# A change to a kernel

A Trainium2 kernel in Tile. Each change is traced through the code before it is run; then its result is given, and at the end why.

## The inputs

From the reference program:

~~~python
D_MODEL = 1024
BATCH = 1
SEQ = 512
DEPTH = 2
N_MIXERS = 2
N_META = 16
EXPAND = 2
E_POOL = EXPAND * D_MODEL
POOL_WINDOWS = (2, 4, 8, 16)
N_POOL_GROUPS = len(POOL_WINDOWS)
POOL_GROUP_DIM = E_POOL // N_POOL_GROUPS
E_HGRN = EXPAND * D_MODEL
HGRN_HEAD_DIM = 128
N_HGRN_HEADS = E_HGRN // HGRN_HEAD_DIM
CHUNK = 64
PAD_FRONT = (-N_META) % CHUNK
N_POOL_LAYERS = (DEPTH + 1) // 2
N_HGRN_LAYERS = DEPTH // 2
EPS = 1e-6
DEPTH_2 = 1
MLA_HEADS = 8
MLA_Q_RANK = 384
MLA_KV_RANK = 256
MLA_NOPE_DIM = 64
MLA_ROPE_DIM = 32
MLA_V_DIM = 64
MLA_QK_DIM = MLA_NOPE_DIM + MLA_ROPE_DIM
FOX_HEADS = 8
FOX_HEAD_DIM = 64
FOX_WIDTH = FOX_HEADS * FOX_HEAD_DIM
MIX_WIDTH = MLA_HEADS * MLA_V_DIM + FOX_WIDTH
ROPE_THETA = 10000.0
BLOCK_Q = 128
IN_SPLITS = (MLA_Q_RANK, MLA_KV_RANK, MLA_ROPE_DIM, FOX_WIDTH, FOX_WIDTH, FOX_WIDTH, FOX_HEADS)
IN_WIDTH = sum(IN_SPLITS)
PEER_HEADS = 8
N_KEYS = 128
N_EXPERTS = N_KEYS * N_KEYS
PEER_QDIM = 256
PEER_HALF = PEER_QDIM // 2
def setup_inputs(seed=0):
    out = dict(first_inputs(seed))
    for name, value in second_inputs(seed + 1).items():
        if name != "x":
            out[name + "_2"] = value
    return out
def setup_inputs(seed=0):
    import zlib
    import numpy as np
    out = dict(_drawn_inputs(seed))
    spreads = {}
    factors = {'b_ada_2': 5.865,
     'norm1_g_2': 8.0,
     'mla_qa_g_2': 8.0,
     'mla_kva_g_2': 8.0,
     'mla_q_g_2': 8.0,
     'mla_k_g_2': 8.0,
     'fox_q_g_2': 8.0,
     'fox_k_g_2': 8.0,
     'norm2_g_2': 6.728}
    for name, (base, spread) in spreads.items():
        noise = np.random.default_rng([zlib.crc32(name.encode()), seed]).standard_normal(out[name].shape)
        drawn = base * np.exp(spread * noise) if base else spread * noise
        out[name] = __import__('jax').numpy.asarray(drawn.astype(out[name].dtype))
    for name, factor in factors.items():
        out[name] = (out[name] * factor).astype(out[name].dtype)
    return out
~~~

## The kernel

This version passes the check below. Parts that the changes do not touch are left out, as marked.

~~~python
from contextlib import ExitStack
import numpy as np
import concourse.bass as bass
import concourse.tile as tile
from concourse import mybir
from concourse._compat import with_exitstack
F32 = mybir.dt.float32
F32R = mybir.dt.float32r
BF = mybir.dt.bfloat16
I32 = mybir.dt.int32
U32 = mybir.dt.uint32
AF = mybir.ActivationFunctionType
ALU = mybir.AluOpType
AX = mybir.AxisListType
PSUM = bass.MemoryType.PSUM
D = 1024
KD = D // 128
T = 512
NM = 16
TT = T + NM
# ... lines 21 to 26 stand in the diff
    norm_w0=8, norm_w1=8, pool_scale=16, lb0=16, lb1=16, o_norm=16, final_w=8, c=8,
    b_ada=48, g1=8, g2=8, qa_g=3, kva_g=2,
)
VOFF = {}
_o = 0
for _k, _n in VECS.items():
    VOFF[_k] = _o
    _o += _n
NVEC = _o
class K:
    pass
def pieces(n):
    return [(0, n - 256), (n - 256, n)]
def w_pools(s, ctx, raw, hl):
    if raw:
        s.wraw = ctx.enter_context(s.tc.tile_pool(name="wraw", reuse_waits="tile", bufs=raw))
    if hl:
        s.whl = ctx.enter_context(s.tc.tile_pool(name="whl", reuse_waits="tile", bufs=hl))
def fetch_w(s, src):
    raw = s.wraw.tile([128, 2048], F32, name="wraw")[:, :src.shape[-1]]
    s.nc.sync.dma_start(out=raw, in_=src)
    return raw
def split_w(s, raw, gran=1024):
    out = []
    for j in range(0, raw.shape[-1], gran):
        a = raw[:, j:j + gran]
        hi, lo = s.gran()
        s.nc.scalar.activation(hi[:, :gran], a, AF.Copy)
        split_lo(s, lo[:, :gran], a, hi[:, :gran])
        out.append((hi, lo))
    return out
def load_w(s, src, gran=1024):
    return split_w(s, fetch_w(s, src), gran)
def split_lo(s, lo, a, hi):
    s.nlo += 1
    eng = s.nc.gpsimd if s.lo_pool[s.nlo % len(s.lo_pool)] else s.nc.vector
    ins = eng.tensor_tensor(lo, a, hi.bitcast(F32), op=ALU.subtract)
    if eng is s.nc.gpsimd:
        s.last_pool = ins
def mm3(s, ps, wh, wl, xh, xl, start, stop):
    nc = s.nc
# ... lines 68 to 81 stand in the diff
        add_sq(s, acc, x[:, k, :], k, pool, tags[1 + k % (len(tags) - 1)], bufs)
    return acc
def token_chunks(n):
    out, t0 = [], 0
    if n % 128:
        out.append((0, n % 128))
        t0 = n % 128
    while t0 < n:
        out.append((t0, t0 + 128))
        t0 += 128
    return out
def bcast_rows(s, dst, r, chunks):
    nc = s.nc
    for g in range(0, len(chunks), 4):
        pb = s.ms.tile([128, 512], F32, name="ms")
        o = 0
        for c in range(g, min(g + 4, len(chunks))):
            a, b = chunks[c]
            nc.tensor.transpose(pb[:, o:o + b - a], r[:b - a, c:c + 1].to_broadcast([b - a, 128]), s.ident[:b - a, :b - a])
            o += b - a
        a0 = chunks[g][0]
        nc.scalar.activation(dst[:, a0:a0 + o], pb[:, :o], AF.Copy)
def rms_cols(s, acc, n, pool, nk=KD):
    nc = s.nc
    chunks = token_chunks(n)
    m = len(chunks)
    ps = s.ms.tile([128, 512], F32, name="ms")
    r = pool.tile([128, 8], F32, name="rms_r", bufs=1)
    nc.gpsimd.memset(r, 1.0)
    for c in reversed(range(m)):
        a, b = chunks[c]
        nc.tensor.matmul(ps[:b - a, c:c + 1], acc[:, a:b], s.ones[:, 0:1], start=True, stop=True)
    for c, (a, b) in enumerate(chunks):
        if c == 0 or c == 1 and chunks[0][1] < 128:
            w = 1 if b - a < 128 else m - c
# ... lines 117 to 125 stand in the diff
def split_k(s, hi, lo, x, col):
    s.nc.scalar.activation(hi, x, AF.Copy, scale=col)
    s.nc.vector.scalar_tensor_tensor(lo, x, col, hi.bitcast(F32), op0=ALU.mult, op1=ALU.subtract)
def mod_begin(s, p):
    nc = s.nc
    s.csil = p.tile([128, D], F32, name="csil")
    c = s.d["c_row"]
    nc.gpsimd.dma_start(out=s.csil, in_=bass.AP(tensor=c.tensor, offset=c.offset, ap=[[0, 128], [1, D]]))
    nc.scalar.activation(s.csil, s.csil, AF.Silu)
    s.mod_pool = p
def mod_part(s, j):
    nc = s.nc
    raw = s.mod_pool.tile([128, D], F32, name="mraw", bufs=2)
    nc.gpsimd.dma_start(out=raw, in_=s.d["w_ada"][j])
    return nc.vector.scalar_tensor_tensor(raw, raw, 1.0, s.csil, op0=ALU.mult, op1=ALU.mult, accum_out=s.mod[:, j:j + 1])
def mod_end(s):
    s.nc.vector.tensor_tensor(s.mod, s.mod, s.vec("b_ada"), op=ALU.add)
def rope_tables(s, p):
# ... lines 144 to 153 left out
    nc.vector.tensor_scalar(n, a, float(1.0 / (2.0 * np.pi)), magic, op0=ALU.mult, op1=ALU.add)
    nc.vector.tensor_scalar(n, n, magic, None, op0=ALU.subtract)
    c1 = 6.28125
    c2 = float(np.float32(np.round((2 * np.pi - c1) * 2.0 ** 21) / 2.0 ** 21))
    c3 = float(2 * np.pi - c1 - c2)
    for cc in (c1, c2, c3):
        nc.vector.scalar_tensor_tensor(a, n, -cc, a, op0=ALU.mult, op1=ALU.add)
    nc.vector.tensor_scalar(a, a, 3.1415925, -3.1415925, op0=ALU.min, op1=ALU.max)
    nc.scalar.activation(s.sin, a, AF.Sin)
    nc.scalar.activation(n, a, AF.Sin, scale=0.5)
    nc.vector.tensor_tensor(n, n, n, op=ALU.mult)
    nc.vector.tensor_scalar(s.cos, n, -2.0, 1.0, op0=ALU.mult, op1=ALU.add)
def hn_tiles(s, ctx):
    ph = ctx.enter_context(s.tc.tile_pool(name="hn", reuse_waits="tile", bufs=1))
    hi = ph.tile([128, KD, TT], F32R, name="hn_hi")
    lo = ph.tile([128, KD, TT], F32R, name="hn_lo")
    return hi, lo, ph.tile([128, TT], F32, name="R")
def pool_layer(s):
    nc, tc, h = s.nc, s.tc, s.h
    with ExitStack() as ctx:
        hctx = ExitStack()
# ... lines 175 to 184 stand in the diff
        sc = p.tile([128, 4, PADN + TT], F32, name="sc")
        for z in (sa, sb, sc):
            nc.gpsimd.memset(z[:, :, 0:PADN], 0.0)
        uh = p.tile([128, 4, TT], F32R, name="uh")
        ul = p.tile([128, 4, TT], F32R, name="ul")
        sg = p.tile([128, 4, TT], F32, name="sg")
        state = {}
        mi = iter(range(48))
        def mods(ins, n=1):
            with tc.issue_after(ins.ins):
                for _ in range(n):
                    j = next(mi, None) if hasattr(s, "csil") else None
                    if j is not None:
                        mod_part(s, j)
        def proj(src, evac):
            for j in range(2):
                w = pre.pop() if pre else load_w(s, src[j])
                for mm in range(2):
                    m = 2 * j + mm
                    for a, b in pieces(TT):
                        ps = s.pj.tile([128, 512], F32, name="pj")
                        for k in range(8):
                            wh, wl = w[k // 4]
                            c0 = (k % 4) * 256 + mm * 128
                            mm3(s, ps[:, :b - a], wh[:, c0:c0 + 128], wl[:, c0:c0 + 128], hi[:, k, a:b], lo[:, k, a:b], k == 0, k == 7)
                        ins = evac(m, a, b, ps[:, :b - a])
                    mods(ins)
        def v_stage(g):
            w = WINDOWS[g]
            def evac(m, a, b, ps):
                ins = nc.vector.tensor_tensor(sa[:, m, PADN + a:PADN + b], ps, R[:, a:b], op=ALU.mult)
                if b == TT:
                    ins = windows(m)
                return ins
            def windows(m):
                cur, nxt = sa, sb
                d = 1
                while d < w:
                    eng = nc.gpsimd if d >= 4 else nc.vector
                    eng.tensor_tensor(nxt[:, m, PADN:], cur[:, m, PADN:], cur[:, m, PADN - d:PADN - d + TT], op=ALU.add)
                    cur, nxt = nxt, (sc if nxt is sb else sb)
                    d *= 2
                nc.vector.tensor_tensor(cur[:, m, PADN:PADN + 16], cur[:, m, PADN:PADN + 16], s.corr[:, g * 16:(g + 1) * 16], op=ALU.mult)
                u = p.tile([128, TT], F32, name="u", bufs=2)
# ... lines 229 to 231 left out
            proj([s.d["pool_w_v"][2 * g + j] for j in range(2)], evac)
        def gate_stage(g):
            def evac(m, a, b, ps):
                x = p.tile([128, 272], F32, name="xg", bufs=2)[:, :b - a]
                ins = nc.vector.tensor_tensor(x, ps, R[:, a:b], op=ALU.mult)
# ... lines 237 to 239 left out
        def grp_stage(g):
            w = load_w(s, s.d["pool_w_grp"][g])
            yh = p.tile([128, 4, TT], F32R, name="yh", bufs=1)
            yl = p.tile([128, 4, TT], F32R, name="yl", bufs=1)
            for m in range(4):
                y = p.tile([128, TT], F32, name="y", bufs=2)
                for a, b in pieces(TT):
# ... lines 247 to 252 left out
                    nc.vector.scalar_tensor_tensor(y[:, a:b], ps[:, :b - a], s.vec("pool_scale")[:, f:f + 1], sg[:, m, a:b], op0=ALU.mult, op1=ALU.mult)
# ... lines 254 to 256 left out
        def out_stage(g):
            yh, yl = state.pop(g)
            srcs = [(j, s.d["pool_w_out"][2 * g + j]) for j in range(2)]
            if g < len(WINDOWS) - 1:
                out_proj(s, srcs, yh, yl, 0, pieces(TT))
# ... lines 262 to 264 left out
            s.hn = nhi, nlo, _ = hn_tiles(s, s.hctx)
            acc = p.tile([128, 272], F32, name="y", bufs=2)
            A, B = pieces(TT)
            def after(k, piece):
                if piece == 1:
                    x = h[:, k, A[0]:A[1]]
                    split_k(s, nhi[:, k, A[0]:A[1]], nlo[:, k, A[0]:A[1]], x, s.vec("norm_w1")[:, k:k + 1])
                    add_sq(s, acc, x, k, p, "u", 2)
            out_proj(s, srcs, yh, yl, 0, (A, B), by_piece=True, after=after)
            s.hn_r = rms_cols(s, acc, A[1] - A[0], s.const)
        G = len(WINDOWS)
        v_stage(0)
        pm = ctx.enter_context(tc.tile_pool(name="p1m", reuse_waits="tile", bufs=1, side="right"))
# ... lines 278 to 290 left out
def hgrn_layer(s):
    nc, tc, h = s.nc, s.tc, s.h
    with ExitStack() as ctx:
        hctx = s.hctx
        hi, lo, R = s.hn
        p = ctx.enter_context(tc.tile_pool(name="p2", reuse_waits="tile", bufs=1, side="right"))
        w2 = ctx.enter_context(tc.tile_pool(name="p2w", reuse_waits="tile", bufs=2, side="right"))
        A, B = pieces(TT)
        rr = {0: s.hn_r}
        xb = h[:, :, B[0]:B[1]]
        scaled_split(s, hi[:, :, B[0]:B[1]], lo[:, :, B[0]:B[1]], xb, s.vec("norm_w1"))
        acc = sum_sq(s, xb, B[1] - B[0], w2, ("k", "s1"), KD, 2)
        lb = p.tile([128, 6, 16], F32, name="lb")
        l0, l1 = s.vec("lb0"), s.vec("lb1")
# ... lines 305 to 308 left out
        nc.vector.tensor_tensor(lb[:, 3], lb[:, 1], lb[:, 2], op=ALU.add)
# ... lines 310 to 312 left out
        nc.vector.tensor_tensor(lb[:, 3], lb[:, 1], lb[:, 2], op=ALU.add)
        nc.vector.tensor_tensor(lb[:, 4], lb[:, 3], lb[:, 1], op=ALU.subtract)
        nc.vector.tensor_scalar(lb[:, 5], lb[:, 4], -1.0, 1.0, op0=ALU.mult, op1=ALU.add)
# ... lines 316 to 321 left out
        cmask = p.tile([128, TT], F32, name="cmask")
# ... lines 323 to 331 left out
        def proj(w, j, lo_t, after=None):
            res = []
            rng = [(NM, TT)] if lo_t else pieces(TT)
            for a, b in rng:
                ps = s.pj.tile([128, 512], F32, name="pj")
                for k in range(8):
                    wh, wl = w[k // 4]
                    c0 = (k % 4) * 256 + j * 128
                    mm3(s, ps[:, :b - a], wh[:, c0:c0 + 128], wl[:, c0:c0 + 128], hi[:, k, a:b], lo[:, k, a:b], k == 0, k == 7)
# ... lines 341 to 344 left out
        def evac(dst, off, pss):
            for a, b, ps in pss:
                nc.vector.tensor_tensor(dst[:, a - off:b - off], ps, R[:, a:b], op=ALU.mult)
        wq = {}
        def load(hd, c):
            wq[hd, c] = load_w(s, s.d["hgrn_w"][hd, c] if hd < HG else s.d["hgrn_w_out"][2 * (HG // 4 - 2) + c])
        def stage_a1(hd):
# ... lines 352 to 355 left out
            if hd == 0:
                def first():
                    bcast_rows(s, R[:, A[0]:A[1]], *rr[0])
                    rr[1] = rms_cols(s, acc, B[1] - B[0], p)
                after = [first, lambda: None, lambda: bcast_rows(s, R[:, B[0]:B[1]], *rr[1])]
            xf = p.tile([128, TT], F32, name="xf")
# ... lines 362 to 366 left out
            x["s1"] = w2.tile([128, TT], F32, name="s1")
            x["k"] = w2.tile([128, TT], F32, name="k")
# ... lines 369 to 371 left out
            sq = p.tile([128, T], F32, name="sq")
            nc.scalar.activation(sq, xq, AF.Sigmoid)
            nc.vector.scalar_tensor_tensor(x["q"], xq, oml[:, hd:hd + 1], sq, op0=ALU.mult, op1=ALU.mult)
            nc.vector.tensor_scalar(x["s1"], x["s1"], 2.0611536e-9, None, op0=ALU.max)
            st[hd] = x
        def stage_a2(hd):
# ... lines 378 to 380 left out
            xi = p.tile([128, TT], F32, name="xi")
# ... lines 382 to 392 left out
            sgm = p.tile([128, T], F32, name="sq")
            nc.scalar.activation(sgm, xg, AF.Sigmoid)
            nc.vector.scalar_tensor_tensor(x["sg"], xg, s.vec("o_norm")[:, hd:hd + 1], sgm, op0=ALU.mult, op1=ALU.mult)
        def blk(ap, B):
            return ap.rearrange("p (n b) -> p n b", b=B)
        def stage_b1(hd):
# ... lines 399 to 403 left out
            b = p.tile([128, TT], F32, name="b")
            nc.vector.tensor_tensor_scan(b, cmask, g, 0.0, op0=ALU.mult, op1=ALU.add)
# ... lines 406 to 440 left out
            Ke = p.tile([128, TT], F32, name="Ke")
# ... lines 442 to 464 left out
            for c in range(3):
                nc.vector.scalar_tensor_tensor(S[:, c + 1], S[:, c], eb[:, c * 128 + 127:c * 128 + 128], pS[:, (c + 1) * 128:(c + 2) * 128], op0=ALU.mult, op1=ALU.add)
# ... lines 467 to 487 left out
        def b2_start(hd):
# ... lines 489 to 499 left out
            nc.vector.tensor_scalar(ss, ss, 1.0 / 128, EPS, op0=ALU.mult, op1=ALU.add)
# ... lines 501 to 504 left out
        def b2_end(hd):
# ... lines 506 to 510 left out
            y = p.tile([128, T], F32, name="sq")
# ... lines 512 to 523 left out
        def out_tail(ks, a, b):
            yh, yl = ys[HG // 4 - 1]
            for j in range(2):
                for mm in range(4):
# ... lines 528 to 533 left out
                    nc.vector.tensor_tensor(h[:, m, NM + a:NM + b], h[:, m, NM + a:NM + b], ps, op=ALU.add)
# ... lines 535 to 556 left out
        for j in range(2):
            tails.append(load_w(s, s.d["hgrn_w_out"][2 * (HG // 4 - 1) + j]))
# ... lines 559 to 565 left out
        sq = [w2.tile([128, 2, T // 2], F32, name=n) for n in ("d", "d", "q", "q")]
        final_squares(s, *H0, [t[:, e] for t in sq for e in range(2)])
# ... lines 568 to 570 left out
def out_proj(s, srcs, yh, yl, off, rngs, pre=None, by_piece=False, after=None):
    nc = s.nc
    def piece(w, m, a, b):
# ... lines 574 to 578 left out
        nc.vector.tensor_tensor(s.h[:, m, off + a:off + b], s.h[:, m, off + a:off + b], ps[:, :b - a], op=ALU.add)
    if by_piece:
        ws = [(j, load_w(s, src)) for j, src in srcs]
# ... lines 582 to 587 left out
    for j, src in srcs:
        w = pre.pop() if pre else load_w(s, src)
# ... lines 590 to 596 left out
def attn_layer(s):
# ... lines 598 to 600 left out
    with ExitStack() as ctx:
        w_pools(s, ctx, 2, 3)
        p = ctx.enter_context(tc.tile_pool(name="p4", reuse_waits="tile", bufs=1))
        pa = s.slabs.enter_context(tc.tile_pool(name="p4a", reuse_waits="tile", bufs=1, side="right"))
        def slab(dt):
            return pa.tile([128, 2, T], dt, name="act", bufs=NSLAB)
        act = [slab(F32R) for _ in range(KD)]
        gf = pa.tile([128, 8], F32, name="gf")
        nc.vector.scalar_tensor_tensor(gf, sc1, 1.0, s.vec("g1"), op0=ALU.add, op1=ALU.mult)
        nc.vector.tensor_tensor(gf, gf, s.vec("final_w"), op=ALU.mult)
        def scales(half):
            o = half * 256
            bcast_rows(s, Rs[:, 1], s.fr[:, half, 1], [(o, o + 128), (o + 128, o + 256)])
            bcast_rows(s, Rs[:, 0], s.fr[:, half, 0], [(o, o + 128), (o + 128, o + 256)])
        def hmod(half):
            ts = slice(half * 256, half * 256 + 256)
            for k in range(KD):
# ... lines 618 to 620 left out
                nc.vector.scalar_tensor_tensor(act[k][:, 1, ts], tmp, sh1[:, k:k + 1], act[k][:, 0, ts].bitcast(F32), op0=ALU.add, op1=ALU.subtract)
# ... lines 622 to 626 left out
        gc = p.tile([128, 4], F32, name="gc")
        nc.gpsimd.dma_start(out=gc, in_=s.d["gcols"])
        b_f = rows[:, 64:72]
        sq_, sf_ = 96 ** -0.5, 0.125
        nc.vector.tensor_scalar(gc[0:64, 0:1], gc[0:64, 0:1], sq_, None, op0=ALU.mult)
        nc.vector.tensor_scalar(gc[0:64, 2:3], gc[0:64, 2:3], sf_, None, op0=ALU.mult)
# ... lines 633 to 648 left out
        def tm_proj(srcs, n, act, nk, per, tt=range(4)):
            pss = {t: s.pj.tile([128, 512], F32, name="pj") for t in tt}
            k = 0
            for src in srcs:
                for wh, wl in load_w(s, src, per * n):
                    for kk in range(per):
                        for t in tt:
# ... lines 656 to 661 left out
                            nc.tensor.matmul(o, al[:, ts], h_, start=False, stop=(k == nk - 1))
# ... lines 663 to 667 left out
        def inv_rms(ss, n, cols):
            nc.vector.tensor_scalar(ss, ss, 1.0 / n, EPS, op0=ALU.mult, op1=ALU.add)
            nc.gpsimd.tensor_tensor(ss, ss, s.mhalf[:, :cols], op=ALU.pow)
        def head_scale(raw, dh):
# ... lines 672 to 674 left out
            nc.vector.tensor_reduce(ss, nr[:, :, :dh], axis=AX.X, op=ALU.add)
# ... lines 676 to 678 left out
        def transposes(src, dh, t, dst, g):
            for half in range(2):
# ... lines 681 to 683 left out
                for e in range(2):
                    o = dst[2 * half + e][:dh, :, t * 128:(t + 1) * 128]
# ... lines 686 to 694 left out
        def fox_norm(raw, t, g, dst, last):
            nr = head_scale(raw, 64)
            if last is None:
# ... lines 698 to 700 left out
            transposes(nr, 65, t, dst, g)
        def mla_norm(raw, t, qk, dst, g):
            nr = head_scale(raw, 96)
            a, b = nr[:, :, 64:80], nr[:, :, 80:96]
            tab = [bc(rope[:, qk, j, t], [128, 8, 16], 1) for j in range(4)]
            rt = p.tile([128, 4, 8, 16], F32, name="rt")
            nc.vector.tensor_tensor(rt[:, 0], a, tab[0], op=ALU.mult)
            nc.gpsimd.tensor_tensor(rt[:, 1], b, tab[1], op=ALU.mult)
            nc.vector.tensor_tensor(rt[:, 2], b, tab[2], op=ALU.mult)
            nc.gpsimd.tensor_tensor(rt[:, 3], a, tab[3], op=ALU.mult)
            nc.vector.tensor_tensor(a, rt[:, 0], rt[:, 1], op=ALU.subtract)
            nc.vector.tensor_tensor(b, rt[:, 2], rt[:, 3], op=ALU.add)
            transposes(nr, 96, t, dst, g)
        def c_norm(craw, off, w, nt, gvec, dst):
            ss = p.tile([128, 4], F32, name="css", bufs=2)
            for t in range(4):
                sq = p.tile([128, 8, 96], F32, name="nrm", bufs=2)
                nc.scalar.activation(sq.rearrange("p a b -> p (a b)")[:, :w], craw[t][:, off:off + w], AF.Square, accum_out=ss[:, t:t + 1])
# ... lines 719 to 721 left out
            for f in range(nt):
# ... lines 723 to 725 left out
                nc.scalar.activation(dst[:, f, 0], pt, AF.Copy, scale=gvec[:, f:f + 1])
                nc.vector.scalar_tensor_tensor(dst[:, f, 1], pt, gvec[:, f:f + 1], dst[:, f, 0].bitcast(F32), op0=ALU.mult, op1=ALU.subtract)
        def forget_gates():
# ... lines 729 to 732 left out
            nc.scalar.activation(za, za, AF.Ln, bias=s.ones[:, 0:1])
# ... lines 734 to 736 left out
            for c in range(4):
                for b in range(c + 1):
                    nc.tensor.matmul(pf[:, c * 8:(c + 1) * 8], s.cc("tri") if b == c else s.ones, lf[:, b], start=(b == 0), stop=(b == c))
# ... lines 740 to 782 left out
        def stream(units, extra, lead=1):
            q = []
            for n in range(len(units) + lead):
# ... lines 786 to 788 left out
                if n >= lead:
                    attend(*q[n - lead])
                    q[n - lead] = None
                    if n - lead in extra:
                        extra[n - lead]()
        craw = [new_raw() for _ in range(4)]
# ... lines 795 to 797 left out
        for half in range(2):
            tt = (2 * half, 2 * half + 1)
            pss = tm_proj([s.d["w_in_c"][j] for j in range(2)], 296, act_h, 8, 2, tt)
            for t in tt:
                nc.scalar.activation(craw[t][:, :256], pss[t][:, :256], AF.Copy)
                nc.vector.tensor_copy(kpe[:, t], pss[t][:, 256:288])
                nc.vector.tensor_tensor(fl[:, t], pss[t][:, 288:296], b_f, op=ALU.add)
# ... lines 805 to 812 left out
        for k in range(KD):
            nc.vector.scalar_tensor_tensor(x[:, k], x[:, k], s.vec("final_w")[:, k:k + 1], Rs[:, 0], op0=ALU.mult, op1=ALU.mult)
        c_norm(craw, 0, 256, 2, s.vec("kva_g"), ckT)
# ... lines 816 to 818 left out
        c_norm(craw, 256, 384, 3, s.vec("qa_g"), cqT)
        raws = [fox_raw(pss[t]) for t in range(4)]
        pss = tm_proj([s.d["w_in_f"][1, j] for j in range(2)], 512, act_h, 8, 2)
        fq = [slab(F32) for _ in range(4)]
        for t in range(4):
            fox_norm(raws[t], t, gc[:, 2:3], fq, None)
        raws = [fox_raw(pss[t]) for t in range(4)]
        pss = tm_proj([s.d["w_in_f"][2, j] for j in range(2)], 512, act_h, 8, 2)
        fk = [slab(F32) for _ in range(4)]
        for t in range(4):
            fox_norm(raws[t], t, gc[:, 3:4], fk, fneg[:, t])
        for t in range(4):
            nc.scalar.activation(Vb[:, t].rearrange("p a b -> p (a b)"), pss[t], AF.Copy)
        def mla_q_proj():
            raw = [new_raw().rearrange("p (a b) -> p a b", a=8) for _ in range(4)]
            for half in range(2):
                pss = tm_proj([s.d["w_uq"][half]], 384, lambda k: (cqT[:, k, 0], cqT[:, k, 1]), 3, 1)
                for t in range(4):
                    nc.scalar.activation(raw[t][:, 4 * half:4 * half + 4].rearrange("p a b -> p (a b)"), pss[t][:, :384], AF.Copy)
            return raw
        def mla_k_proj():
            raw = [new_raw().rearrange("p (a b) -> p a b", a=8) for _ in range(4)]
            for half in range(2):
                pss = tm_proj([s.d["w_ukv"][half]], 512, lambda k: (ckT[:, k, 0], ckT[:, k, 1]), 2, 1)
                for t in range(4):
                    pv = pss[t].rearrange("p (h e) -> p h e", h=4)
                    nc.scalar.activation(raw[t][:, 4 * half:4 * half + 4, :64], pv[:, :, :64], AF.Copy)
                    nc.vector.tensor_copy(Va[:, t, 4 * half:4 * half + 4], pv[:, :, 64:])
            for t in range(4):
                nc.gpsimd.tensor_copy(raw[t][:, :, 64:96], bc(kpe[:, t], [128, 8, 32], 1))
            return raw
        extra = {}
        raw_q = mla_q_proj()
        mq = [slab(F32) for _ in range(4)]
# ... lines 853 to 859 stand in the diff
        extra[9] = k_start
        for t in range(4):
            extra[14 + 4 * t] = lambda t=t: mla_norm(st["raw"][t], t, 1, mk, gc[:, 1:2])
        stream([(fq, fk, Vb, 65, h, i, 4) for h in range(8) for i in range(4)], extra)
        stream([(mq, mk, Va, 96, h, i, 0) for h in range(8) for i in range(4)], {})
        s.oT = oT
def final_squares(s, a, b, sq):
    s.sq = sq
    for k in range(KD):
        s.nc.scalar.activation(sq[k], s.h[:, k, NM + a:NM + b], AF.Square)
def final_stats(s, half):
    nc = s.nc
    ps = s.ms.tile([128, 512], F32, name="ms")
    for k in range(KD):
        for c in range(2):
            nc.tensor.matmul(ps[:, 2 * c:2 * c + 2], s.sq[k][:, c * 128:(c + 1) * 128], s.of[:, k], start=(k + c == 0), stop=(k == KD - 1 and c == 1), skip_group_check=True)
    pv = ps[:, 0:4].rearrange("p (c two) -> p two c", two=2)
    r, t = s.fr[:, half], s.fr[:, half, 2]
    nc.vector.tensor_scalar(r[:, 0], pv[:, 0], 1.0 / D, EPS, op0=ALU.mult, op1=ALU.add)
    nc.vector.reciprocal(t, r[:, 0])
    nc.vector.tensor_tensor(t, t, pv[:, 1], op=ALU.mult)
    nc.vector.tensor_scalar(r[:, 1], t, 1.0 / D, EPS, op0=ALU.mult, op1=ALU.add)
    nc.gpsimd.tensor_tensor(r[:, 0:2], r[:, 0:2], s.mhalf[:, :4].rearrange("p (a b) -> p a b", a=2), op=ALU.pow)
# ... lines 883 to 888 stand in the diff
E1, E2 = 1, 2
QU = (1, 3, 5, 7, 9, 11, 13, 15)
GT = 16
CAND = ((0, 2, 16), (2, 2, 5), (4, 4, 3), (8, 8, 1))
def top16(s, p, src, vals, idx, n):
    nc = s.nc
    nc.vector.max(vals[:, 0:8], src)
    nc.vector.max_index(idx[:, 0:8], vals[:, 0:8], src)
    rest = p.tile([128, n], F32, name=f"rest{n}", bufs=2)
    nc.vector.match_replace(rest, vals[:, 0:8], src, -3e38)
    nc.vector.max(vals[:, 8:16], rest)
    nc.vector.max_index(idx[:, 8:16], vals[:, 8:16], rest)
def peer(s, out, stop):
    nc, tc = s.nc, s.tc
    x = s.h[:, :, NM:]
    ga1, sh2, sc2, ga2 = (s.mod[:, 8 * j:8 * j + 8] for j in range(2, 6))
    CG = 3
    with ExitStack() as ctx:
        dram = ctx.enter_context(tc.tile_pool(name="dr", bufs=1, space=bass.MemoryType.DRAM))
        Gd = dram.tile([TD // GT, 128, 128, GT], F32, name="Gd")
        Ad = dram.tile([NA, 128, TD], F32, name="Ad")
# ... lines 910 to 913 left out
        s.lo_pool = (0, 1)
        pA = ctx.enter_context(tc.tile_pool(name="psA", reuse_waits="tile", bufs=2, space=PSUM))
        act = [p0.tile([128, T], F32R, name=f"h2_{k}") for k in range(16)]
        hi, lo = act[0::2], act[1::2]
# ... lines 918 to 920 left out
        nc.vector.scalar_tensor_tensor(gs, sc2, 1.0, s.vec("g2"), op0=ALU.add, op1=ALU.mult)
        Rs = [pt.tile([128, 256], F32, name=f"R{half}") for half in range(2)]
        def w_o(half, js):
            ts = slice(half * 256, half * 256 + 256)
            for j in js:
                w = load_w(s, s.d["w_o"][j])
                for mm in range(2):
# ... lines 928 to 933 left out
                    nc.vector.scalar_tensor_tensor(x[:, m, ts], ps, ga1[:, m:m + 1], x[:, m, ts], op0=ALU.mult, op1=ALU.add)
        def squares(half):
            return sum_sq(s, x[:, :, half * 256:half * 256 + 256], 256, pt, ("ssq", "sqb"), KD, 2)
        tail = {}
        def h2(half, ks):
            ts = slice(half * 256, half * 256 + 256)
            for k in ks:
                tmp = pt.tile([128, 256], F32, name="tmp", bufs=2)
                nc.vector.scalar_tensor_tensor(tmp, x[:, k, ts], gs[:, k:k + 1], Rs[half], op0=ALU.mult, op1=ALU.mult)
                nc.vector.tensor_scalar(tmp, tmp, sh2[:, k:k + 1], None, op0=ALU.add)
                nc.scalar.activation(hi[k][:, ts], tmp, AF.Copy)
                nc.vector.tensor_tensor(lo[k][:, ts], tmp, hi[k][:, ts].bitcast(F32), op=ALU.subtract)
# ... lines 946 to 951 left out
        def qp_mm(w, m, ps, a, b):
            for k in range(8):
                wh, wl = w[k // 4]
                c0 = (k % 4) * 256 + (m % 2) * 128
                mm3(s, ps[:, a:b], wh[:, c0:c0 + 128], wl[:, c0:c0 + 128], hi[k][:, a:b], lo[k][:, a:b], k == 0, k == 7)
        w_o(0, range(4))
        acc = squares(0)
        w_o(1, (0,))
        r = rms_cols(s, acc, 256, pt)
        w_o(1, (1,))
        bcast_rows(s, Rs[0], *r)
# ... lines 963 to 977 left out
        w = load_w(s, s.d["w_pq"][0])
        acc = squares(1)
        early = {}
        for m in range(EARLY):
            if m % 2 == 0 and m:
                w = load_w(s, s.d["w_pq"][m // 2])
# ... lines 984 to 986 left out
            if m == E1:
                r = rms_cols(s, acc, 256, pt)
            if m == E2:
                bcast_rows(s, Rs[1], *r)
        h2(1, range(8))
        def gather_steps():
            for hd in range(8):
                for k in range(16):
                    c = 16 * hd + k
                    row = p.tile([128, D], F32, name="grow", bufs=5)
                    with tc.issue_after(s.last_pool.ins):
                        nc.gpsimd.indirect_dma_start(out=row, out_offset=None, in_=s.d["peer_u"], in_offset=bass.IndirectOffsetOnAxis(ap=gidx[:, c:c + 1], axis=0))
                    nc.vector.scalar_tensor_tensor(row, row, 1.0, h2t, op0=ALU.mult, op1=ALU.mult, accum_out=ga[:, c:c + 1])
                    yield
                w = ga[:, 16 * hd:16 * hd + 16]
                nc.scalar.activation(w, w, AF.Gelu_apprx_tanh)
                nc.vector.tensor_tensor(w, w, gg[:, 16 * hd:16 * hd + 16], op=ALU.mult)
                for k in range(16):
                    c = 16 * hd + k
                    row = p.tile([128, D], F32, name="grow", bufs=5)
                    with tc.issue_after(s.last_pool.ins):
                        nc.gpsimd.indirect_dma_start(out=row, out_offset=None, in_=s.d["peer_v"], in_offset=bass.IndirectOffsetOnAxis(ap=gidx[:, c:c + 1], axis=0))
                    nc.vector.scalar_tensor_tensor(yg, row, ga[:, c:c + 1], yg, op0=ALU.mult, op1=ALU.add)
                    yield
        gsteps = gather_steps()
        def gather(n):
# ... lines 1013 to 1018 stand in the diff
                ublk[j], ublk[j + 1] = w
            wh, wl = ublk.pop(j)
            ps = pA.tile([128, 512], F32, name="A")[:, :TD]
            for k in range(KD):
                c = slice(k * 128, (k + 1) * 128)
                mm3(s, ps, wh[:, c], wl[:, c], hi[k][:, :TD], lo[k][:, :TD], k == 0, k == KD - 1)
            a = p.tile([128, TD], F32, name="gA", bufs=3)
            nc.scalar.activation(a, ps, AF.Gelu_apprx_tanh)
            return a
        with actx:
            q = actx.enter_context(tc.tile_pool(name="p5a", reuse_waits="tile", bufs=1))
            qctx = ExitStack()
            q1 = qctx.enter_context(tc.tile_pool(name="p5q", reuse_waits="tile", bufs=1))
            skT = q1.tile([128, 16, 128], F32, name="skT")
            nc.scalar.dma_start(out=skT, in_=s.d["skT"])
            tv = q.tile([128, 4, 16, 16], F32, name="tv")
            ti = q.tile([128, 4, 16, 16], U32, name="ti")
            tops = q.tile([128, 4, 8, 16], F32, name="tops")
            topc = q.tile([128, 4, 8, 16], U32, name="topc")
            order = (3, 0, 1, 2)
            nu = 0
            for m in range(16):
# ... lines 1041 to 1043 left out
                else:
                    if m % 2 == 0:
                        w = load_w(s, s.d["w_pq"][m // 2])
# ... lines 1047 to 1055 left out
                for c in order:
                    top16(s, q, sc[:, c], tv[:, c, m], ti[:, c, m], 128)
                if m % 2:
# ... lines 1059 to 1061 left out
                    for a0, na, nb in CAND:
                        v1 = tv[:, :, m - 1, a0:a0 + na].rearrange("p c (a o) -> p c a o", o=1).to_broadcast([128, 4, na, nb])
                        v2 = tv[:, :, m, 0:nb].rearrange("p c (o b) -> p c o b", o=1).to_broadcast([128, 4, na, nb])
                        nc.vector.tensor_tensor(cand[:, :, o:o + na * nb].rearrange("p c (a b) -> p c a b", a=na), v1, v2, op=ALU.add)
                        o += na * nb
                    for c in order:
                        top16(s, q, cand[:, c], tops[:, c, hd], topc[:, c, hd], 62)
                if m in QU:
                    nc.scalar.dma_start(out=Ad[nu], in_=u_mm(nu))
                    nu += 1
# ... lines 1072 to 1074 left out
            def post(c):
# ... lines 1076 to 1081 left out
                nc.vector.tensor_reduce(sm, g, axis=AX.X, op=ALU.add)
# ... lines 1083 to 1090 left out
                nc.vector.tensor_scalar(ja, pos, 16.0, -53.0, op0=ALU.is_ge, op1=ALU.add)
                for st in (32.0, 37.0, 42.0, 45.0, 48.0, 51.0):
                    nc.vector.scalar_tensor_tensor(ja, pos, st, ja, op0=ALU.is_ge, op1=ALU.add)
                nc.vector.scalar_tensor_tensor(ja, pos, 53.0, ja, op0=ALU.max, op1=ALU.add)
                nc.vector.tensor_scalar(jb, pos, 30.0, None, op0=ALU.add)
                for lo_, hi_, wd in ((0.0, 2.0, 16.0), (2.0, 4.0, 5.0), (4.0, 8.0, 3.0), (8.0, 15.0, 1.0)):
                    nc.vector.tensor_scalar(cl, ja, hi_, lo_, op0=ALU.min, op1=ALU.max)
                    nc.vector.scalar_tensor_tensor(jb, cl, -wd, jb, op0=ALU.mult, op1=ALU.add)
                for two in range(2):
# ... lines 1100 to 1103 left out
                    of = oh.rearrange("p h k j -> p (h k) j")
                    nc.vector.tensor_tensor(of, bc(iota16, [128, 128, 16], 1), bc(jf, [128, 128, 16], 2), op=ALU.is_equal)
                    nc.gpsimd.tensor_tensor(oh, oh, xf.rearrange("p h (o j) -> p h o j", o=1).to_broadcast([128, 8, 16, 16]), op=ALU.mult)
                    e = q.tile([128, 128], F32, name=f"e{two}", bufs=2)
                    nc.vector.tensor_reduce(e, of, axis=AX.X, op=ALU.add)
# ... lines 1109 to 1111 left out
            nc.vector.scalar_tensor_tensor(gidx, e1, 128.0, e2, op0=ALU.mult, op1=ALU.add)
            nc.vector.tensor_copy(gg, g)
            def g_steps():
                iota = s.cc("iota")
                for c in range(TD // 128):
# ... lines 1117 to 1119 left out
                        nc.tensor.transpose(pt[:, j * 128:(j + 1) * 128], e[j], s.ident)
                    eT = q2.tile([128, 3, 128], F32, name="eT", bufs=2)
                    nc.scalar.activation(eT.rearrange("p a b -> p (a b)"), pt[:, :384], AF.Copy)
                    yield
                    for t0 in range(0, 128, GT):
                        gb = q2.tile([128, 128, GT], F32, name="gb", bufs=2)
                        for t1 in range(0, GT, 4):
                            pg = ms.tile([128, 512], F32, name="ms")
                            t = t0 + t1
                            L = q2.tile([128, 4, 128], F32, name="L", bufs=3)
                            nc.vector.tensor_tensor(L, bc(iota, [128, 4, 128], 1), bc(eT[:, 0, t:t + 4], [128, 4, 128], 2), op=ALU.is_equal)
                            for t2 in range(4):
                                Rr = q2.tile([128, 128], F32, name="Rr", bufs=6)
                                nc.vector.tensor_scalar(Rr, iota, eT[:, 1, t + t2:t + t2 + 1], eT[:, 2, t + t2:t + t2 + 1], op0=ALU.is_equal, op1=ALU.mult)
                                nc.tensor.matmul(pg[:, t2 * 128:(t2 + 1) * 128], L[:, t2], Rr, start=True, stop=True)
                            nc.scalar.activation(gb[:, :, t1:t1 + 4].rearrange("p e t -> p t e"), pg.rearrange("p (t e) -> p t e", t=4), AF.Copy)
                            yield
                        tb = (c * 128 + t0) // GT
# ... lines 1138 to 1156 stand in the diff
        for i in range(64):
            if iv >= n_v or iu < n_uv and iu * n_v <= iv * n_uv:
                order += [NA + 2 * iu, NA + 2 * iu + 1]
                iu += 1
            else:
                order += [2 * iv, 2 * iv + 1]
                iv += 1
        gview = Gd.rearrange("b p e t -> p b e t")
        gcache = {}
        def g_block(j):
            grp = j // 8
            if grp not in gcache:
                t = r.tile([128, TD // GT, 8, GT], F32, name="gr", bufs=3)
                nc.scalar.dma_start(out=t, in_=gview[:, :, grp * 8:(grp + 1) * 8, :])
                gcache[grp] = t
            return gcache[grp][:, :, j % 8, :]
        def v_mm(n, j, a):
            first, last = n == 0, n == len(order) - 1
            w = r.tile([128, TD], F32, name="W", bufs=2)
            nc.vector.tensor_tensor(w.rearrange("p (b t) -> p b t", t=GT), a.rearrange("p (b t) -> p b t", t=GT), g_block(j), op=ALU.mult)
            wh = r.tile([128, TD], F32R, name="Wh", bufs=2)
            wl = r.tile([128, TD], F32R, name="Wl", bufs=2)
            nc.scalar.activation(wh, w, AF.Copy)
            s.last_pool = nc.gpsimd.tensor_tensor(wl, w, wh.bitcast(F32), op=ALU.subtract)
            if j % 2 == 0:
                v = load_w(s, s.d["peer_vt"][:, j // 2])
                vblk[j], vblk[j + 1] = v
            vh, vl = vblk.pop(j)
            for c in range(TD // 128):
                cs = slice(c * 128, (c + 1) * 128)
                for n2 in range(2):
                    ns = slice(n2 * 512, (n2 + 1) * 512)
# ... lines 1189 to 1195 stand in the diff
                a = u_mm(j)
            else:
                a = p.tile([128, TD], F32, name="gA", bufs=3)
                nc.scalar.dma_start(out=a, in_=Ad[j])
            v_mm(n, j, a)
            want = left * (n + 1) // (len(order) - 4)
            gather(max(0, want - done))
            done = max(done, want)
        gather(256)
        rctx.close()
        r = ctx.enter_context(tc.tile_pool(name="p5c", reuse_waits="tile", bufs=1))
        yt = r.tile([128, 4, D], F32, name="yt")
        for c in range(3):
            nc.scalar.activation(yt[:, c, 0:512], ys[c][0], AF.Copy)
            nc.vector.tensor_copy(yt[:, c, 512:], ys[c][1])
        for k in range(KD):
            pt = pA.tile([128, 512], F32, name="A")
            for c in range(4):
                src = yg if c == CG else yt[:, c]
                nc.tensor.transpose(pt[:, c * 128:(c + 1) * 128], src[:, k * 128:(k + 1) * 128], s.ident)
            o = r.tile([128, T], F32, name="o", bufs=2)
            nc.vector.scalar_tensor_tensor(o, pt, ga2[:, k:k + 1], x[:, k], op0=ALU.mult, op1=ALU.add)
            nc.sync.dma_start(out=out[k], in_=o)
@with_exitstack
def body(ctx, tc, d, out, stop=None, dbg=None):
    nc = tc.nc
    s = K()
    s.nc, s.tc, s.d = nc, tc, d
    s.nlo = 0
    s.gran = lambda: tuple(s.whl.tile([128, 1024], F32R, name=n) for n in ("whi", "wlo"))
    s.lo_pool = (0, 0, 0, 1)
    const = ctx.enter_context(tc.tile_pool(name="const", reuse_waits="tile", bufs=1))
    s.const = const
    pctx = ExitStack()
    s.ms = pctx.enter_context(tc.tile_pool(name="ms", reuse_waits="tile", bufs=4, space=PSUM))
    s.pj = pctx.enter_context(tc.tile_pool(name="pj", reuse_waits="tile", bufs=4, space=PSUM))
    s.h = const.tile([128, KD, TT], F32, name="h")
# ... lines 1233 to 1242 stand in the diff
    s.ones = cb[:, COFF["ones"]:COFF["ones"] + 128]
    s.mhalf = cb[:, COFF["mhalf"]:COFF["mhalf"] + 32]
    s.cc = lambda n: cb[:, COFF[n]:COFF[n] + CONSTS[n].shape[1]]
    s.mod = const.tile([128, 48], F32, name="mod")
    s.fr = const.tile([128, 2, 3, 2], F32, name="fr")
    s.of = const.tile([128, KD, 2], F32, name="of")
    nc.gpsimd.tensor_copy(s.of[:, :, 0], s.ones[:, 0:KD])
    fw = s.vec("final_w")
    nc.gpsimd.tensor_tensor(s.of[:, :, 1], fw, fw, op=ALU.mult)
    s.sin = const.tile([128, 4, 16], F32, name="sin")
    s.cos = const.tile([128, 4, 16], F32, name="cos")
    def dump(name, t):
        if dbg is not None and name in dbg:
            nc.sync.dma_start(out=dbg[name], in_=t)
    s.dump = dump
    wctx = ExitStack()
    w_pools(s, wctx, 2, 4)
    pool_layer(s)
    dump("h1", s.h)
    if stop == 1:
        s.hctx.close()
        wctx.close()
        pctx.close()
        return
    hgrn_layer(s)
    wctx.close()
    dump("h2", s.h)
    if stop == 2:
        pctx.close()
# ... lines 1272 to 1276 left out
def _consts():
    c = {}
    c["ident"] = np.eye(128)
    c["ones"] = np.ones((128, 128))
    c["mhalf"] = np.full((128, 32), -0.5)
    corr = np.ones((4, 16))
# ... lines 1283 to 1306 left out
def layout(i):
# ... lines 1308 to 1310 left out
    h0 = np.concatenate([f["meta_tokens"], f["x"][0]], axis=0).T
    d["h0"] = h0.reshape(KD, 128, TT)
    d["consts"] = np.concatenate(list(CONSTS.values()), axis=1)
    v = dict(
        norm_w0=f["norm_w"][0], norm_w1=f["norm_w"][1], pool_scale=f["pool_scale"][0],
        lb0=f["hgrn_lb_logits"][0], lb1=f["hgrn_lb_logits"][1], o_norm=f["hgrn_o_norm"][0],
        final_w=f["final_norm_w"], c=f["c_2"][0], b_ada=f["b_ada_2"], g1=f["norm1_g_2"], g2=f["norm2_g_2"],
# ... lines 1318 to 1321 left out
    d["pool_w_v"], d["pool_w_gate"] = w[:8], w[8:]
# ... lines 1323 to 1330 left out
    one = np.ones(64, np.float32)
# ... lines 1332 to 1348 left out
def kernel(**inputs):
# ... lines 1350 to 1359 left out
    out = nc.dram_tensor("out_0_dram", (KD, 128, T), F32, kind="ExternalOutput").ap()
# ... lines 1361 to 1365 left out
~~~

## The check

Each version is built for the chip and then run in the instruction-level simulator with its race detector on. The run must end, and the outputs must be finite and agree with the reference within bounds. A version can fail by a data race, a semaphore race, a deadlock, NaN or inf, wrong values, a read of memory that it has not written, or a refusal by the build. The simulator fills memory that was never written with NaN and refuses most reads of bytes that still belong to an earlier tile. Tile gives a tile its slot at its first write; tiles of one tag take their slots in the order in which the code first writes them, while other ready work may be reordered; a deadlock over slots is found when the kernel is built.

## Change 1, to the kernel above

~~~diff
--- before.py
+++ after.py
@@ -21,6 +21,8 @@
 EPS = 1e-6
 WINDOWS = (2, 4, 8, 16)
 HG = 16
+KS = 2
+SQP = 1
 MG = 2
 NSLAB = 18
 VECS = dict(
@@ -68,14 +70,14 @@
     nc.tensor.matmul(ps, wh, xh, start=start, stop=False)
     nc.tensor.matmul(ps, wh, xl, start=False, stop=False)
     nc.tensor.matmul(ps, wl, xh, start=False, stop=stop)
-def add_sq(s, acc, x, k, pool, tag, bufs):
+def add_sq(s, acc, x, k, pool, tag, bufs, eng=None):
     nc = s.nc
     if k == 0:
         nc.scalar.activation(acc, x, AF.Square)
         return
     sq = pool.tile([128, x.shape[-1]], F32, name=tag, bufs=bufs)
     nc.scalar.activation(sq, x, AF.Square)
-    nc.vector.tensor_tensor(acc, acc, sq, op=ALU.add)
+    (eng or nc.vector).tensor_tensor(acc, acc, sq, op=ALU.add)
 def sum_sq(s, x, n, pool, tags, nk, bufs):
     acc = pool.tile([128, n], F32, name=tags[0])
     for k in range(nk):
@@ -117,9 +119,6 @@
             nc.vector.tensor_scalar(r[:b - a, c:c + w], ps[:b - a, c:c + w], 1.0 / (nk * 128), EPS, op0=ALU.mult, op1=ALU.add)
     nc.gpsimd.tensor_tensor(r[:, :m], r[:, :m], s.mhalf[:, :m], op=ALU.pow)
     return r, chunks
-def rms_rows(s, x, n, dst, pool, nk=KD, tags=("ssq", "ssq_a", "ssq_b"), bufs=1):
-    acc = sum_sq(s, x, n, pool, tags, nk, bufs)
-    bcast_rows(s, dst, *rms_cols(s, acc, n, pool, nk))
 def scaled_split(s, hi, lo, x, vec, nk=KD):
     for k in range(nk):
         split_k(s, hi[:, k, :], lo[:, k, :], x[:, k, :], vec[:, k:k + 1])
@@ -175,10 +174,20 @@
         hi, lo, R = hn_tiles(s, hctx)
         p = ctx.enter_context(tc.tile_pool(name="p1", reuse_waits="tile", bufs=1, side="right"))
         nw = s.vec("norm_w0")
-        scaled_split(s, hi, lo, h, nw)
-        pre = [load_w(s, s.d["pool_w_v"][0])]
+        h0 = s.d["h0"].rearrange("k p t -> p k t")
+        nc.sync.dma_start(out=h[:, 0:2], in_=h0[:, 0:2])
+        pre = [fetch_w(s, s.d["pool_w_v"][0])]
+        for k in range(2, KD, 2):
+            nc.sync.dma_start(out=h[:, k:k + 2], in_=h0[:, k:k + 2])
+        nc.gpsimd.dma_start(out=s.cb, in_=s.d["consts"])
+        scaled_split(s, hi[:, 0:KS], lo[:, 0:KS], h[:, 0:KS], nw, KS)
+        pre = [split_w(s, pre[0])]
+        scaled_split(s, hi[:, KS:], lo[:, KS:], h[:, KS:], nw[:, KS:], KD - KS)
         with tc.tile_pool(name="p1s", reuse_waits="tile", bufs=1, side="right") as ps_:
-            rms_rows(s, h, TT, R, ps_)
+            acc = ps_.tile([128, TT], F32, name="ssq")
+            for k in range(KD):
+                add_sq(s, acc, h[:, k], k, ps_, "ssq_a", 2, nc.gpsimd if SQP else nc.vector)
+            bcast_rows(s, R, *rms_cols(s, acc, TT, ps_))
         PADN = 16
         sa = p.tile([128, 4, PADN + TT], F32, name="sa")
         sb = p.tile([128, 4, PADN + TT], F32, name="sb")
@@ -853,7 +862,7 @@
         mk = []
         st = {}
         for t in range(4):
-            extra[1 + 3 * t] = lambda t=t: mla_norm(raw_q[t], t, 0, mq, gc[:, 0:1])
+            extra[2 + 3 * t] = lambda t=t: mla_norm(raw_q[t], t, 0, mq, gc[:, 0:1])
         def k_start():
             st["raw"] = mla_k_proj()
             mk.extend(slab(F32) for _ in range(4))
@@ -883,6 +892,8 @@
     nc.vector.tensor_tensor(r[:, 1], r[:, 0], r[:, 1], op=ALU.mult)
 TD = 384
 NA = 80
+G0, GR = 40, 6
+PRE = 6
 SIDE = 2
 EARLY = 4
 H2 = 4
@@ -1013,6 +1024,12 @@
             for _ in range(n):
                 next(gsteps, None)
         ublk, vblk = {}, {}
+        early_g = [0]
+        def ahead(j, gather):
+            nc.scalar.dma_start(out=Ad[j], in_=u_mm(j))
+            n = max(0, j + 1 - G0) * GR // 4
+            gather(n - early_g[0])
+            early_g[0] = max(n, early_g[0])
         def u_mm(j):
             if j % 2 == 0:
                 w = load_w(s, s.d["peer_ut"][j // 2])
@@ -1138,19 +1155,18 @@
                         nc.scalar.dma_start(out=Gd[tb], in_=gb)
             s.lo_pool = (1,)
             side = g_steps()
-            for j in range(nu, NA):
-                a = u_mm(j)
-                nc.scalar.dma_start(out=Ad[j], in_=a)
-                for _ in range(SIDE):
-                    next(side, None)
-                gather(1 if j >= 24 else 0)
+            while True:
+                ahead(nu, gather)
+                if not sum(next(side, 0) is None for _ in range(SIDE)):
+                    break
+                nu += 1
+            nu += 1
             for _ in side:
                 pass
         yp = ctx.enter_context(tc.tile_pool(name="psY", reuse_waits="tile", bufs=1, space=PSUM))
         rctx = ExitStack()
         r = rctx.enter_context(tc.tile_pool(name="p5b", reuse_waits="tile", bufs=1))
         ys = [[yp.tile([128, 512], F32, name=f"y{c}{n}") for n in range(2)] for c in range(TD // 128)]
-        s.lo_pool = (0, 0, 0, 1)
         order = []
         n_uv, n_v = (128 - NA) // 2, NA // 2
         iu = iv = 0
@@ -1189,7 +1205,13 @@
                     nc.tensor.matmul(ys[c][n2], wh[:, cs], vh[:, ns], start=first, stop=False)
                     nc.tensor.matmul(ys[c][n2], wh[:, cs], vl[:, ns], start=False, stop=False)
                     nc.tensor.matmul(ys[c][n2], wl[:, cs], vh[:, ns], start=False, stop=last)
-        left = 256 - (NA - 24)
+        for j in range(nu, NA):
+            ahead(j, gather)
+            if j == NA - PRE:
+                g_block(order[0])
+                g_block(next(j for j in order if j < NA))
+        s.lo_pool = (0, 0, 0, 1)
+        left = 256 - early_g[0]
         done = 0
         for n, j in enumerate(order):
             if j >= NA:
@@ -1233,10 +1255,7 @@
     vecs = const.tile([128, NVEC], F32, name="vecs")
     nc.sync.dma_start(out=vecs, in_=d["vecs"])
     s.vec = lambda n: vecs[:, VOFF[n]:VOFF[n] + VECS[n]]
-    for k in range(KD):
-        nc.scalar.dma_start(out=s.h[:, k, :], in_=d["h0"][k])
     cb = const.tile([128, NCONST], F32, name="cb")
-    nc.gpsimd.dma_start(out=cb, in_=d["consts"])
     s.cb = cb
     s.ident = cb[:, COFF["ident"]:COFF["ident"] + 128]
     s.corr = cb[:, COFF["corr"]:COFF["corr"] + 64]
~~~

### Trace

1. Hunks in order.
- Constants `KS = 2`, `SQP = 1`.
- `add_sq` gains `eng`, which picks the engine of the accumulate into `acc` (SBUF).
- `rms_rows` is removed.
- `pool_layer`: loads `h` by four sync DMAs of two k-slices, fetches the first weight into tag `wraw`, loads `s.cb` by a gpsimd DMA, splits in two parts, and builds `acc` ("ssq") with "ssq_a" at two buffers.
- `extra[1 + 3 * t]` becomes `extra[2 + 3 * t]`.
- Constants `G0, GR = 40, 6`, `PRE = 6`.
- `early_g` and `ahead` are added: a write of `Ad[j]` plus gathers.
- The side loop becomes `while True`, and `s.lo_pool` is reset later.
- A second `ahead` loop runs after psY and p5b open, with two `g_block` prefetches; `left` changes.
- `body`: the loads of `s.h` and of `cb` are removed.

2. `add_sq` on GpSimd. Does any operand lie in PSUM? `acc` is `ps_.tile(...)` and `sq` is `pool.tile(...)` with pool `ps_`, both SBUF. The Trainium skill's PSUM page bars GpSimd from PSUM only, so the add is legal. At k = 0 the Square writes `acc` whole; for k = 1..7 the add reads bytes already written. "ssq_a" at two buffers of 528 x 4 = 2112 bytes alternates, each consumed by the add of its own trip. The other callers pass no `eng` and keep `nc.vector`.

3. `rms_rows` removal. The only printed call was the one in `pool_layer`, and its three steps are now spelled out there: `sum_sq`'s loop, `rms_cols`, `bcast_rows`. The shapes agree: `acc` is [128, 528], and `h[:, k]` is [128, 528].

4. `h` in `pool_layer`. `h0[:, 0:2]` is [128, 2, 528] against `h[:, 0:2]`, the same shape. The loop runs k = 2, 4, 6, so all eight slices are written. The first reads are `scaled_split` on slices 0 and 1, then on 2 to 7, each traced after its DMA. In `body` the printed lines between the tile call and `pool_layer(s)` do not read `s.h`. The new slices `hi[:, KS:]` and `nw[:, KS:]` with nk = 6 cover k = 2..7. `pre` first holds a raw [128, 2048] tile; `split_w` turns it into two (hi, lo) pairs before `proj` pops it, and `proj` indexes `w[k // 4]` with 0 or 1. That part closes.

5. `cb`. Who writes it before its first read? The only printed write is now `nc.gpsimd.dma_start(out=s.cb, in_=s.d["consts"])` inside `pool_layer`. After the hunk `body` has `cb = const.tile(...)`, then `s.cb = cb` and views: `s.ident`, `s.corr`, `s.ones`, `s.mhalf`. Views alone read nothing.

6. The lines following those views in `body` are these:
`s.of = const.tile([128, KD, 2], F32, name="of")`
`nc.gpsimd.tensor_copy(s.of[:, :, 0], s.ones[:, 0:KD])`
This copy is an instruction, not a view. It reads `cb[:, COFF["ones"]:COFF["ones"] + 8]`, 32 bytes on each of 128 partitions. It stands before `pool_layer(s)`, in which the load of `cb` is traced. Dependencies are taken in code order, so the copy has no earlier write to wait for; the later DMA gets a write-after-read edge on the copy instead. Both sit on the GpSimd queue, the copy first.

7. Could something else fill those bytes first? `vecs` has its own tile and its own sync DMA. The lines from `s.h = const.tile` up to `s.ones` are printed across the hunk and its context, and the only filler of `cb` there was the deleted `nc.gpsimd.dma_start(out=cb, in_=d["consts"])`. `tile()` gives no slot; the first write does, and that write is traced after the read. The neighbouring `s.of[:, :, 1]` reads `fw` from `vecs`, which is loaded, so only column 0 is affected. No line closes this: the copy reads memory that was never written.

8. How far would it spread if the read were let through? `s.of[:, :, 0]` would hold the NaN fill, and `final_stats` uses `s.of[:, k]` as the moving operand of its matmuls, giving NaN in the row statistics `s.fr`. That comes far later; the read itself is met first.

9. `extra`. The q keys become 2, 5, 8, 11; `extra[9]` is `k_start`, and the k keys are 14, 18, 22, 26. No key collides. Formerly t = 3 ran at 10, after 9; now it runs at 11, also after 9. The order of the callbacks is therefore unchanged. `mq` is needed only by the second stream.

10. The side loop. `nu` is 8 on entry, from the eight members of `QU`. `g_steps` yields 3 x (1 + 8 x 4) = 99 times over the printed yields. `next(side, 0)` gives None while live and 0 when spent. Trip 1 runs j = 8 with two Nones; trip 50 runs j = 57 with one None; trip 51 runs j = 58 with none and breaks, and the last line makes `nu` 59. `u_mm(58)` loaded the pair 58 and 59 into `ublk`, so the later `ahead(59)` pops a live entry. The second loop takes 59..79, so every `Ad` row below 80 is written before the final loop reads it.

11. Gathers. At j = 58, n = 19 x 6 // 4 = 28; at j = 79, n = 40 x 6 // 4 = 60. `early_g[0]` ends at 60, `left` is 196, and the closing `gather(256)` exhausts the rest, so the total stays 256. Below j = 39, n is 0.

12. PSUM during the second loop: psY takes 3 x 2 = 6 banks and psA 2, making 8 of 8. That is the same set the old final loop used with `u_mm`.

13. Prefetch. n_uv = 24 and n_v = 40, so `order` begins with 80 (iu = 0). `g_block(80)` is group 10, and the first j below 80 is 0, group 0. Two of the three "gr" slots are filled. The generator's `j` is local to it, so the outer loop is undisturbed. `Gd` is fully written once `for _ in side` has drained.

14. Weighing. The `ahead` loops and the prefetch close on their counts. The fault is the moved constant load: `s.of[:, :, 0]` copies from `cb` before anything writes it, on every schedule, since no earlier writer exists to order against. It is met near the start of the run or when the tile is looked up, before any output could turn NaN. The forecast is a read of memory never written.

Verdict before the run: it reads memory that it has not written, or goes out of bounds (chance of passing: 4 in 100).

### Result

The version read memory that it had not written, or went out of bounds.

~~~text
RuntimeError: Attempt to read data for sbuf tensor cb_67 (id: 8) accessed memory that's uninitialized
~~~

## Trying a fix

Steps 5 to 7 found it: the message names `cb_67`, the tile `cb`, uninitialized when `nc.gpsimd.tensor_copy(s.of[:, :, 0], s.ones[:, 0:KD])` reads it before `pool_layer`. Column 0 needs only ones, so a memset supplies them and the later load of `cb` can stay.

~~~diff
--- before.py
+++ after.py
@@ -1266,5 +1266,5 @@
     s.fr = const.tile([128, 2, 3, 2], F32, name="fr")
     s.of = const.tile([128, KD, 2], F32, name="of")
-    nc.gpsimd.tensor_copy(s.of[:, :, 0], s.ones[:, 0:KD])
+    nc.gpsimd.memset(s.of[:, :, 0], 1.0)
     fw = s.vec("final_w")
     nc.gpsimd.tensor_tensor(s.of[:, :, 1], fw, fw, op=ALU.mult)
~~~

The constant `ones` is all 1.0, so `s.of[:, :, 0]` keeps its values and `body` no longer reads `cb` before `pool_layer` loads it. The printed readers there, `bcast_rows` and `rms_cols`, come after that load. The patch adds no tile and no space. What remains is a second fault the first one hid: the early gathers and prefetch late in `peer`, whose counts close but whose slots and space rest partly on left-out lines. Chance of passing: 88 in 100.

The patched version passed the check.

The passing run confirms that the copy in `body` was the only fault the check meets, and that the early gathers and the prefetch feared in the forecast hold in the simulator; the patched version was not run on a chip. The memset cures the fault and adds no wait on the load of `cb`. The list of readers before the run left one out: `windows` in `pool_layer` also reads `cb`, through `s.corr`, and it too comes after the load. No part of the change is given up. The copy could instead be kept and moved behind the load in `pool_layer`.

## Why change 1 failed

The deciding rule is that a read needs an earlier write in code order: Tile takes dependencies in that order, so a load traced later cannot feed the copy and can only wait for it. The rule comes from the code and Tile's tracking. Before the change, the load in `body` stood ahead of the copy and protected it.

By the code a chip would be harmed (not run): column 0 of `s.of` would take whatever SBUF held in `cb`, no printed line rewrites it, and `final_stats` multiplies by it.

The trace in hindsight. The forecast was right, and steps 5 to 7 decide it. Recounted: 8 values are 32 bytes; the side generator's printed yields come to 3 x 33 = 99, the loop breaks on trip 51 at j = 58, and `nu` becomes 59; the gathers are 28 at j = 58 and 60 at j = 79, leaving 196 of 256.

The message does not name the reading instruction or say at which stage it was raised; the pass after that one copy was replaced settles which read it was. Step 10 rests partly on left-out lines of `g_steps`, step 9 on left-out lines of `stream`. The patched version keeps every other part of the change, so those doubts end in a simulator pass, though no run tested a hunk alone.

To carry over. When a load of a shared constant tile is moved into a later function, list every instruction, not only every view, that stands between the old and the new place and check whether it reads the tile.
